# A change to a kernel

A Trainium2 kernel in Tile. Each change is traced through the code before it is run; then its result is given, and at the end why.

## The inputs

From the reference program:

~~~python
D_MODEL = 2048
BATCH = 1
SEQ = 256
DEPTH = 2
HEAD_DIM = 128
Q_BLOCK = 128
GRID_W = 64
ROPE_THETA = 10000.0
NORM_EPS = 1e-6
NEG_INF = -1e30
A_HEADS = 8
DILATED_BRANCHES = ((128, 1), (512, 4), (2048, 16))
B_Q_HEADS = 8
B_KV_HEADS = 2
B_GROUP = B_Q_HEADS // B_KV_HEADS
C_HEADS = 16
C_Q_RANK = 512
C_KV_RANK = 512
C_NOPE_DIM = 128
C_ROPE_DIM = 64
C_V_DIM = 128
D_FF = 5632
CONV_WIDTH = 3
A_QKV_COLS = 3 * A_HEADS * HEAD_DIM
B_Q_COLS = B_Q_HEADS * HEAD_DIM
B_KV_COLS = B_KV_HEADS * HEAD_DIM
IN0_COLS = A_QKV_COLS + B_Q_COLS + 2 * B_KV_COLS
MIX0_WIDTH = (A_HEADS + B_Q_HEADS) * HEAD_DIM
IN1_COLS = C_Q_RANK + C_KV_RANK + C_ROPE_DIM
MIX1_WIDTH = C_HEADS * C_V_DIM
kernel_name = 'hybrid_dilated_gqa_mla_convglu_encoder'
_drawn_inputs = setup_inputs
def setup_inputs(seed: int = 0) -> dict:
    key = jax.random.key(seed)
    ks = jax.random.split(key, 32)
    f32 = jnp.float32
    def w(k, shape, fan_in):
        return jax.random.normal(k, shape, f32) * fan_in ** -0.5
    def gain(k, n):
        return 1.0 + 0.02 * jax.random.normal(k, (n,), f32)
    return {
        'x': jax.random.normal(ks[0], (BATCH, SEQ, D_MODEL), f32),
        'l0_mix_pre': gain(ks[1], D_MODEL),
        'l0_w_in': w(ks[2], (D_MODEL, IN0_COLS), D_MODEL),
        'l0_q_norm': gain(ks[3], HEAD_DIM),
        'l0_k_norm': gain(ks[4], HEAD_DIM),
        'l0_w_out': w(ks[5], (MIX0_WIDTH, D_MODEL), MIX0_WIDTH),
        'l0_mix_post': gain(ks[6], D_MODEL),
        'l0_ffn_pre': gain(ks[7], D_MODEL),
        'l0_w_up': w(ks[8], (D_MODEL, 2 * D_FF), D_MODEL),
        'l0_conv_w': w(ks[9], (CONV_WIDTH, D_FF), CONV_WIDTH),
        'l0_conv_b': 0.02 * jax.random.normal(ks[10], (D_FF,), f32),
        'l0_w_down': w(ks[11], (D_FF, D_MODEL), D_FF),
        'l0_ffn_post': gain(ks[12], D_MODEL),
        'l1_mix_pre': gain(ks[13], D_MODEL),
        'l1_w_in': w(ks[14], (D_MODEL, IN1_COLS), D_MODEL),
        'l1_q_a_norm': gain(ks[15], C_Q_RANK),
        'l1_kv_a_norm': gain(ks[16], C_KV_RANK),
        'l1_w_uq': w(ks[17], (C_Q_RANK, C_HEADS * (C_NOPE_DIM + C_ROPE_DIM)), C_Q_RANK),
        'l1_w_ukv': w(ks[18], (C_KV_RANK, C_HEADS * (C_NOPE_DIM + C_V_DIM)), C_KV_RANK),
        'l1_w_out': w(ks[19], (MIX1_WIDTH, D_MODEL), MIX1_WIDTH),
        'l1_mix_post': gain(ks[20], D_MODEL),
        'l1_ffn_pre': gain(ks[21], D_MODEL),
        'l1_w_up': w(ks[22], (D_MODEL, 2 * D_FF), D_MODEL),
        'l1_conv_w': w(ks[23], (CONV_WIDTH, D_FF), CONV_WIDTH),
        'l1_conv_b': 0.02 * jax.random.normal(ks[24], (D_FF,), f32),
        'l1_w_down': w(ks[25], (D_FF, D_MODEL), D_FF),
        'l1_ffn_post': gain(ks[26], D_MODEL),
    }
def setup_inputs(seed=0):
    import zlib
    import numpy as np
    out = dict(_drawn_inputs(seed))
    spreads = {}
    factors = {'l0_q_norm': 5.985,
     'l0_k_norm': 5.957,
     'l0_mix_post': 2.918,
     'l0_ffn_pre': 3.306,
     'l0_conv_b': 4.57,
     'l0_ffn_post': 4.868,
     'l1_mix_pre': 4.84,
     'l1_q_a_norm': 8.0,
     'l1_kv_a_norm': 5.088,
     'l1_mix_post': 18.488,
     'l1_ffn_pre': 13.273,
     'l1_conv_b': 19.311,
     'l1_ffn_post': 29.014}
    for name, (base, spread) in spreads.items():
        noise = np.random.default_rng([zlib.crc32(name.encode()), seed]).standard_normal(out[name].shape)
        drawn = base * np.exp(spread * noise) if base else spread * noise
        out[name] = __import__('jax').numpy.asarray(drawn.astype(out[name].dtype))
    for name, factor in factors.items():
        out[name] = (out[name] * factor).astype(out[name].dtype)
    return out
~~~

## The kernel

This version passes the check below. Parts that the changes do not touch are left out, as marked.

~~~python
from collections import deque
from contextlib import ExitStack
import numpy as np
import concourse.bass as bass
import concourse.tile as tile
from concourse import mybir
F32 = mybir.dt.float32
F32R = mybir.dt.float32r
BF16 = mybir.dt.bfloat16
AF = mybir.ActivationFunctionType
ALU = mybir.AluOpType
AX = mybir.AxisListType
P = 128
T = 256
D = 2048
KD = D // P
DFF = 5632
KF = DFF // P
NFG = DFF // 512
HD = 128
EPS = 1e-6
NEG = -1e30
HOLD = 3
PARTED = 5
HELD = 5
EARLY = 4
LAGS = 3, 2, 1
XM = 0, 1, 3, 2
ROWS = 31, 31
PAIRS = 6
LEAD = 5, 1
def down_order(h):
    plain = [("plain", p, o) for o in range(2) for p in range(PAIRS, KF // 2)]
    out, plain = plain[:LEAD[h]], deque(plain[LEAD[h]:])
    for p in range(PAIRS):
        for j in (0, None, None, 1, None, 2, 3, None):
            out.append(plain.popleft() if j is None else ("seven", p, j))
    return out + list(plain)
class Seven:
    def __init__(self, a, b):
        self.srcs, self.raw = (a, b), None
    def load(self, model):
        if self.raw is None:
            self.raw = []
            for src, tag in zip(self.srcs, "ab"):
                raw = model.room.tile([P, 1024], F32, tag=f"seven_{tag}", name=f"seven_{tag}", bufs=1)
                model.nc.sync.dma_start(out=raw, in_=src)
                self.raw.append(raw)
    def step(self, model, j):
        a, b = self.raw
        return (a, a, b, self.t2)[j] if j else a
    def sums(self, model):
        nc = model.nc
        a, b = self.raw
        self.t2 = model.room.tile([P, 512], F32, tag="seven_t", name="seven_t", bufs=1)
        a0, a1, b0, b1 = a[:, :512], a[:, 512:], b[:, :512], b[:, 512:]
        for out, x, y in ((a0, b0, a0), (self.t2, b1, a0), (a1, a1, self.t2), (b0, b1, b0)):
            nc.vector.tensor_tensor(out=out, in0=x, in1=y, op=ALU.subtract)
G_NAMES = ["l0_mix_pre", "l0_ffn_pre", "l1_mix_pre", "l1_ffn_pre",
           "l0_conv_w", "l0_conv_b", "l1_conv_w", "l1_conv_b"]
G_COLS = [16] * 4 + [3 * KF, KF] * 2
G_AT = {n: sum(G_COLS[:i]) for i, n in enumerate(G_NAMES)}
G_ALL = sum(G_COLS)
class Model:
    def __init__(self, ctx, tc, a, out):
        self.tc, self.nc, self.a, self.out = tc, tc.nc, a, out
        self.soon, self.bg, self.running = [], deque(), []
        self.held = deque()
        self.gate, self.lead, self.led = (), None, 8
        pool = lambda name, **k: ctx.enter_context(tc.tile_pool(name=name, **k))
        self.const = pool("const", bufs=1)
        self.act = pool("act", bufs=1)
        self.wp = pool("wp", bufs=1)
        self.small = pool("small", bufs=2)
        self.ps = pool("ps", bufs=4, space=bass.MemoryType.PSUM)
    def now(self, gen, after=()):
        self.soon.append((gen, tuple(after)))
        return gen
    def later(self, gen, after=()):
        self.bg.append((gen, tuple(after)))
        return gen
    def alive(self, gen):
        return gen in self.running or any(g is gen for g, _ in self.soon) or any(g is gen for g, _ in self.bg)
    def ready(self, after):
        return not any(self.alive(g) for g in after)
    def tick(self, width=4):
        for item in list(self.soon):
            if self.ready(item[1]) and next(item[0], StopIteration) is StopIteration:
                self.soon.remove(item)
        while self.bg and len(self.running) < width and self.ready(self.bg[0][1]):
            self.running.append(self.bg.popleft()[0])
        for g in list(self.running):
            if next(g, StopIteration) is StopIteration:
                self.running.remove(g)
    def finish(self, gen):
        while self.alive(gen):
            self.tick()
    def drain(self):
        while self.soon or self.bg or self.running:
            self.tick()
    def plan(self, chunks):
        self.chunks = list(chunks)
        self.at = 0
        self.made = {}
        self.loaded = {}
        self.spot = {}
    def _load(self, i):
        if i >= len(self.chunks) or i in self.loaded or i < self.at or i in self.made:
            return
        if isinstance(self.chunks[i], tuple):
            self.chunks[i][0].load(self)
            self.loaded[i] = None
            return
        raw = self.wp.tile([P, 1024], F32, tag="raw", name="raw", bufs=4)
        self.nc.sync.dma_start(out=raw, in_=self.chunks[i])
        self.loaded[i] = raw
    def _split(self, i, parts=1, late=False):
# ... lines 118 to 120 left out
        raw = self.loaded.pop(i)
        seven, step = self.chunks[i] if raw is None else (None, 0)
        if seven:
            raw = seven.step(self, step)
        if i in self.spot:
            hi, lo = self.spot.pop(i)()
        else:
            hi = self.wp.tile([P, 1024], F32R, tag="whi", name="whi", bufs=PARTED)
            lo = self.wp.tile([P, 1024], F32R, tag="wlo", name="wlo", bufs=PARTED)
        n = raw.shape[-1] // parts
        def low(s=slice(0, 1024)):
            nc = self.nc
            nc.vector.tensor_tensor(out=lo[:, s], in0=raw[:, s], in1=hi[:, s].bitcast(F32), op=ALU.subtract)
        with self.behind(self.gate):
            for j in range(parts):
                s = slice(n * j, n * j + n)
                self.nc.scalar.copy(hi[:, s], raw[:, s])
                if not late:
                    low(s)
        if seven and step == 0:
            seven.sums(self)
        self.made[i] = (hi, lo)
        if late:
            return low
    def behind(self, instructions):
        stack = ExitStack()
        for ins in instructions:
            stack.enter_context(self.tc.issue_after(ins.ins))
        return stack
    def weights(self, upto=None):
        i = self.at
        if upto is None:
            upto = i + (2 if self.lead else 3)
            self.follow()
        for j in range(i, upto):
            self._split(j)
        for j in range(upto, i + 6):
            self._load(j) if j < upto + 4 else None
        self.at += 1
        return self.made.pop(i)
    def follow(self):
        if self.lead and not next(self.lead, False):
            self.lead, self.gate = None, ()
    def psum(self, tag, dtype=F32):
        return self.ps.tile([P, 512], dtype, tag=tag, name="ps", bufs=4)
    def warm(self, n):
        ps = self.psum("acc")
        for _ in range(n):
            self.tc.keep_in_program_order(
                self.nc.tensor.matmul(ps[:, :T], self.zeros[:, :P], self.zeros, start=True, stop=True))
    def acc(self, n):
        while self.held and sum(k for _, k in self.held) + n > 4:
            self.finish(self.held.popleft()[0])
        return [self.psum("acc") for _ in range(n)]
    def evac(self, gen, n, after=()):
        self.now(gen, after)
        self.held.append((gen, n))
        return gen
    def mm3(self, ps, lh, ll, rh, rl, start, stop):
        mm = self.nc.tensor.matmul
        mm(ps, lh, rh, start=start, stop=False)
        mm(ps, lh, rl, start=False, stop=False)
        return mm(ps, ll, rh, start=False, stop=stop)
    def proj_t(self, nk, x, tag, rows=0, opening=False):
        mm = self.nc.tensor.matmul
        out = self.opening(x) if opening else [self.psum(tag) for _ in range(4)]
        for c in range(EARLY if opening else 0, nk // 2):
            hi, lo = self.weights()
            for i in range(4):
                s = [slice(kk * 512 + i * P, kk * 512 + (i + 1) * P) for kk in range(2)]
                order = (0, 1, 2, 3) if 4 * c + i < rows else (0, 2, 1, 3)
                for n in order:
                    part, kk = divmod(n, 2)
                    k = 2 * c + kk
                    if part == 0:
                        mm(out[i], hi[:, s[kk]], x(k), start=k == 0, stop=False, skip_group_check=opening)
                    else:
                        mm(out[i][:, :T], lo[:, s[kk]], x(k)[:, :T], start=False, stop=k == nk - 1,
                           skip_group_check=opening)
            self.tick()
        return out
    def proj_tok(self, nk, x, order=None, before={}, hold=0):
        out = self.acc(2)
        order = order or list(range(nk))
        n = nk // 2
        def chunk(c, t, w):
            ts = slice(t * P, (t + 1) * P)
            for kk in range(2):
                k = 2 * c + kk
                s = slice(kk * 512, (kk + 1) * 512)
                xh, xl = x(order[k])
                ins = self.mm3(out[t], xh[:, ts], xl[:, ts], w[0][:, s], w[1][:, s], k == 0, k == nk - 1)
            return ins
        for c in range(n - hold):
            if c in before:
                before[c]()
            w = self.weights()
            for t in range(2):
                chunk(c, t, w)
            self.tick()
        if hold:
            last = self.at + hold
            ws = [self.weights(last) for _ in range(hold)]
            for i in range(EARLY):
                self._load(last + i)
            for i in range(EARLY - 1):
                self._split(last + i)
            for c in range(n - hold, n):
                chunk(c, 0, ws[c - n + hold])
            return out, [lambda c=c, w=w: chunk(c, 1, w) for c, w in zip(range(n - hold, n), ws)]
        return out
    def proj_pair(self, x):
        ps, = self.acc(1)
        v = ps.rearrange("p (i t) -> p i t", i=2)
        hi, lo = self.weights()
        for i in range(2):
            for k in range(4):
                s = slice(k * 256 + i * P, k * 256 + (i + 1) * P)
                xh, xl = x(k)
                self.mm3(v[:, i, :], hi[:, s], lo[:, s], xh, xl, k == 0, k == 3)
        self.tick()
        return v
    def turn(self, out, x):
        self.tc.keep_in_program_order(self.nc.tensor.transpose(out, x, self.ident_r))
    def turn_whole(self, out, x):
        self.tc.keep_in_program_order(self.nc.tensor.transpose(out, x, self.ident))
    def joined(self, sp, out, ps):
        b = sp.tile([P, T], F32, tag="half", name="half", bufs=2)
        self.nc.scalar.copy(b, ps[:, T:])
        self.nc.vector.tensor_tensor(out=out, in0=ps[:, :T], in1=b, op=ALU.add)
        return out
    def col(self, tag, n=1, bufs=2):
        return self.small.tile([P, n], F32, tag=tag, name=tag, bufs=bufs)
    def heron(self, s, v, r):
        nc = self.nc
        nc.vector.tensor_tensor(out=r, in0=s, in1=s, op=ALU.mult)
        nc.vector.tensor_tensor(out=r, in0=r, in1=v, op=ALU.add)
        nc.vector.reciprocal(out=r, in_=r)
        nc.vector.scalar_tensor_tensor(out=r, in0=s, scalar=2.0, in1=r, op0=ALU.mult, op1=ALU.mult)
    def rstd_over(self, ss, r, n, dim):
# ... lines 261 to 263 left out
        out = self.small.tile([P, 2, n], F32, tag=f"rr{n}", name="rr", bufs=4)
# ... lines 265 to 274 left out
    def square_sums(self, acc, x):
        junk = self.small.tile([P, 512], BF16, tag="junk", name="junk", bufs=1)
        self.nc.scalar.activation(junk[:, :x.shape[-1]], x, AF.Square, accum_out=acc)
    def table(self, f, x):
        self.nc.scalar.activation(self.spare, x, f)
    def pre_norm(self, sp=None):
        nc = self.nc
        yield
        ss = self.small.tile([P, 2, 4], F32, tag="ss", name="ss", bufs=2)
        for c in range(4):
            while self.led <= 2 * c:
                yield
            for t in range(2):
                with self.behind(self.gate if sp is not None else ()):
                    self.square_sums(ss[:, t, c:c + 1], self.x[c][:, t, :])
            yield
        tot, v, s = self.col("tot", 2), self.col("prev", 2), self.col("pres", 2)
        self.r = self.col("prer", 2)
        nc.vector.tensor_reduce(out=tot, in_=ss, op=ALU.add, axis=AX.X)
        nc.vector.tensor_scalar(out=v, in0=tot, scalar1=1.0 / D, scalar2=EPS, op0=ALU.mult, op1=ALU.add)
        nc.scalar.activation(s, v, AF.Sqrt)
        self.heron(s, v, self.r)
        yield
        if sp is not None:
            pb = self.psum("at")
            for t in range(2):
                nc.tensor.matmul(pb[:, t * P:(t + 1) * P], self.r[:, t:t + 1].broadcast_to([P, P]), self.ident,
                                 start=True, stop=True)
            self.rb = sp.tile([P, T], F32, tag="rb", name="rb", bufs=1)
            nc.vector.tensor_copy(self.rb, pb[:, :T])
    def gain(self, name, i=0):
        c = G_AT[name] + i
        return self.g[:, c:c + 1]
    def split(self, k, src, pre, s=slice(0, T)):
        nc = self.nc
        c, j = divmod(k, 4)
        if self.xhl[c] is None:
            self.xhl[c] = self.act.tile([P, 4, 2, T], F32R, tag=f"xm{XM[c]}", name=f"xhl{c}")
        xh, xl = self.xhl[c][:, j, 0, s], self.xhl[c][:, j, 1, s]
        return self.parted_by(xh, xl, src[:, s], self.gain(pre, k))
    def x_parts(self):
        x = self.xhl
        return lambda k: (x[k // 4][:, k % 4, 0, :], x[k // 4][:, k % 4, 1, :])
    def out_proj(self, nk, parts, post, pre, spots, order=None, before={}):
        nc = self.nc
        ss = self.small.tile([P, 2, 4], F32, tag="ss", name="ss", bufs=2)
        m, gains = [], []
        def gain_row(c):
            gains.append(self.gain_row(post, c))
        def scaled(c, t):
            return nc.vector.tensor_tensor(out=m[c][:, t, :], in0=ps[t], in1=gains[c], op=ALU.mult)
        gain_row(0)
        for c in range(3):
            gain_row(c + 1)
            ps = self.proj_tok(nk, parts, order, before if c == 0 else {})
            if c % 2 == 0:
                both = self.act.tile([P, 2, 2, 512], F32, tag=f"xm{XM[2 + c // 2]}", name=f"m{c}")
# ... lines 332 to 338 left out
        for i, spot in enumerate(spots):
            self.spot[self.at + nk // 2 + i] = spot
        ps, later = self.proj_tok(nk, parts, order, hold=HELD)
        self.crossing(m, part, ps, lambda t: scaled(3, t), later, pre)
    def gain_row(self, post, c):
        gb = self.small.tile([P, 512], F32, tag="gb", name="gb", bufs=2)
        self.nc.sync.dma_start(out=gb, in_=self.a["post"][post:post + 1, 512 * c:512 * c + 512].broadcast_to([P, 512]))
        return gb
    def three(self, ss):
        part = self.col("part", 2)
        self.nc.vector.tensor_reduce(out=part, in_=ss[:, :, 0:3], op=ALU.add, axis=AX.X)
        self.nc.vector.tensor_scalar(out=part, in0=part, scalar1=1.0 / D, scalar2=EPS, op0=ALU.mult, op1=ALU.add)
        return part
    def factor(self, t, sums, part):
        nc = self.nc
        cols = self.col("post", 4)
        acc, s, v, u = (cols[:, n:n + 1] for n in range(4))
        r = self.col("postr")
        self.square_sums(acc, sums)
        root = nc.scalar.activation(s, acc, AF.Sqrt, scale=1.0 / D, bias=part[:, t:t + 1])
        nc.vector.tensor_scalar(out=v, in0=acc, scalar1=1.0 / D, scalar2=part[:, t:t + 1],
                                op0=ALU.mult, op1=ALU.add)
        nc.vector.scalar_tensor_tensor(out=u, in0=s, scalar=s, in1=v, op0=ALU.mult, op1=ALU.add)
# ... lines 362 to 364 left out
    def crossing(self, m, part, ps, scaled3, later, pre):
        nc, base = self.nc, self.at
        r, tp = [], [None] * 8
        self.xhl = [None] * 4
        full = slice(0, 512)
        def add(c, t, s=full):
            x = self.x[c][:, t, s]
            return nc.vector.scalar_tensor_tensor(out=x, in0=m[c][:, t, s], scalar=r[t], in1=x,
                                                  op0=ALU.mult, op1=ALU.add)
        def turns(p, t):
            if tp[p] is None:
                tp[p] = self.psum("at").rearrange("p (i t) -> p i t", i=2)
            for i in range(2):
                k = 2 * p + i
                ins = nc.tensor.transpose(tp[p][:, i, t * P:(t + 1) * P],
                                          self.x[k // 4][:, t, (k % 4) * P:(k % 4 + 1) * P], self.ident)
            return ins
        def halves(p, t):
            for i in range(2):
                ins = self.split(2 * p + i, tp[p][:, i, :], pre, slice(t * P, t * P + P))
            return ins
        def whole(p, after=()):
            if p % 2 == 0:
                add(p // 2, 1)
            for t in range(2):
                turns(p, t)
            for i in range(2):
                h, l = self.split(2 * p + i, tp[p][:, i, :], pre)
            return l
        def rest():
            for p in range(EARLY + 3, 8):
                with self.behind(self.gate):
                    whole(p)
                self.led = p + 1
                yield True
        root, dve, col = self.factor(0, ps[0], part)
        r.append(col)
# ... lines 402 to 405 left out
        dve = add(1, 0)
        with self.behind([root]):
            low = self._split(base + EARLY - 1, late=True)
        pe = later[2]()
# ... lines 410 to 431 left out
        self.xin = base, pe, root, dve, low, add, turns, halves, whole, rest
    def opening(self, x):
        mm = self.nc.tensor.matmul
        base, pe, root, dve, wlo, add, turns, halves, whole, rest = self.xin
# ... lines 436 to 438 left out
        half = lambda a, t: a.rearrange("p (a t) -> p a t", a=2)[:, :, t * P:(t + 1) * P]
        def high(c, i, t):
            for kk in range(2):
                ins = mm(half(out[i], t), ws[c][0][:, cols(kk, i)], half(x(2 * c + kk), t),
                         start=c + kk + t == 0, stop=False, skip_group_check=True)
            return ins
        def low(c):
            for kk in range(2):
                for i in range(4):
                    ins = mm(out[i][:, :T], ws[c][1][:, cols(kk, i)], x(2 * c + kk)[:, :T],
                             start=False, stop=False, skip_group_check=True)
            return ins
        def order(step, *a):
            nonlocal pe
            with self.behind([pe]):
                pe = step(*a)
# ... lines 455 to 496 left out
        def factor(t, sums):
            r.append(self.factor(t, sums, part)[-1])
        def add(c, t, s):
            x = self.x[c][:, t, s]
            return nc.vector.scalar_tensor_tensor(out=x, in0=m[c][:, t, s], scalar=r[t], in1=x,
                                                  op0=ALU.mult, op1=ALU.add)
# ... lines 503 to 517 left out
        def turns(p, t):
            if t == 0:
                tp[p] = self.psum("at").rearrange("p (i t) -> p i t", i=2)
            for i in range(2):
                k = 2 * p + i
                nc.tensor.transpose(tp[p][:, i, t * P:(t + 1) * P],
                                    self.x[k // 4][:, t, (k % 4) * P:(k % 4 + 1) * P], self.ident)
# ... lines 525 to 553 left out
        def rest():
            for p in range(1, 8):
                with self.behind([last]):
                    pair(p)
                self.led = p + 1
                yield True
# ... lines 560 to 562 left out
    def attend(self, scores, sc, mask, v, v_gen, put, sp):
# ... lines 564 to 568 left out
        ps = self.psum("at").rearrange("p (i k) -> p i k", i=2)
# ... lines 570 to 575 left out
        p = sp.tile([P, 2, T], F32, tag="p", name="p", bufs=self.p_bufs)
# ... lines 577 to 600 left out
        pT = sp.tile([P, 2, 2, T], F32R, tag="pT", name="pT", bufs=2)
# ... lines 602 to 618 left out
        nc.vector.tensor_tensor(out=l, in0=po, in1=h.bitcast(F32), op=ALU.subtract)
    def parted(self, hi, lo, x):
        self.nc.scalar.copy(hi, x)
        self.nc.vector.tensor_tensor(out=lo, in0=x, in1=hi.bitcast(F32), op=ALU.subtract)
    def parted_by(self, hi, lo, x, r):
        h = self.nc.scalar.activation(hi, x, AF.Copy, scale=r)
        return h, self.nc.vector.scalar_tensor_tensor(out=lo, in0=x, scalar=r, in1=hi.bitcast(F32),
                                                      op0=ALU.mult, op1=ALU.subtract)
    def mixed(self, sp):
        oh = [sp.tile([P, 4, T], F32R, name=f"oh{i}") for i in range(4)]
        ol = [sp.tile([P, 4, T], F32R, name=f"ol{i}") for i in range(4)]
        return lambda h: (oh[h // 4][:, h % 4, :], ol[h // 4][:, h % 4, :])
    def turned(self, sp, ps, n, block, tab, put, scale=None):
        nc = self.nc
        whole = []
        for t in range(2):
            x = ps[t][:, :n * P]
            y = sp.tile([P, 512], F32, tag="y", name="y", bufs=4)[:, :n * P]
            z = sp.tile([P, 512], F32, tag="z", name="z", bufs=1)[:, :n * P]
# ... lines 638 to 640 left out
            def times(out, a, b):
                if scale is not None and scale.__code__.co_argcount == 1:
                    nc.vector.scalar_tensor_tensor(out=out, in0=a, scalar=scale(t), in1=b,
                                                   op0=ALU.mult, op1=ALU.mult)
                else:
                    nc.vector.tensor_tensor(out=out, in0=a, in1=b, op=ALU.mult)
# ... lines 647 to 669 left out
    def first_x(self, sp):
        xt = []
        def load(p):
            xt.append(sp.tile([P, 2, T], F32, tag=f"k{p % 4}", name="xt", bufs=1))
            self.nc.sync.dma_start(out=xt[p], in_=self.a["xt"][:, 2 * p:2 * p + 2, :])
        def pair(p):
            for j in range(2):
                self.split(2 * p + j, xt[p][:, j, :], "l0_mix_pre")
        def rest():
            for p in range(1, 8):
                pair(p)
                if p + 3 < 8:
                    load(p + 3)
                yield True
# ... lines 684 to 689 left out
    def mixer0(self, pre):
        nc, tc, a = self.nc, self.tc, self.a
        with tc.tile_pool(name="mix0", bufs=1) as sp:
            self.first_x(sp)
            self.ident = self.const.tile([P, P], F32, name="ident")
            nc.scalar.dma_start(out=self.ident, in_=a["ident"])
            self.ident_r = self.const.tile([P, P], F32R, name="ident_r")
# ... lines 697 to 700 left out
            table = lambda tag, name: sp.tile([P, 2, 2, 1, P], F32, tag=tag, name=name, bufs=1)
            tabA, tabB = [], [table("tab0", "tabB0"), table("tab1", "tabB1")]
            vB = sp.tile([P, 2, 2, 256], F32R, name="vB")
            kB = sp.tile([P, 2, 2, T], F32R, name="kB")
            def first_loads():
                for _ in range(5):
                    yield
                for c in range(4):
                    self.x[c] = self.act.tile([P, 2, 512], F32, name=f"x{c}")
                    nc.sync.dma_start(out=self.x[c], in_=a["x"][c])
                    if c == 1:
                        raw = table("tab2", "tabraw")
                        nc.sync.dma_start(out=raw, in_=a["ropeB"])
                        z = sp.tile([P, 512], F32, tag="z", name="z", bufs=1)
# ... lines 715 to 732 left out
            def head_rstd(ps, n, factor, put):
                ss = self.small.tile([P, 2, n], F32, tag=f"hs{n}", name="hs", bufs=2)
                for t in range(2):
                    for i in range(n):
                        self.square_sums(ss[:, t, i:i + 1], ps[t][:, i * P:(i + 1) * P])
                yield
                rr = self.rstd_over(ss, self.r, n, HD)
                if factor != 1.0:
                    nc.vector.tensor_scalar(out=rr, in0=rr, scalar1=factor, scalar2=None, op0=ALU.mult)
                put.append(rr)
            def evac_kvB(ps):
                for t in range(2):
                    self.parted_by(vB[:, 0, t, :], vB[:, 1, t, :], ps[t][:, 256:], self.r[:, t:t + 1])
                got = []
                yield from head_rstd(ps, 2, 1.0, got)
                yield from self.turned(sp, ps, 2, 32, tabB[1], lambda i: kB[:, i],
                                       lambda t, i: got[0][:, t, i:i + 1])
            def q_tiles():
                return [sp.tile([P, 2, T], F32R, tag=f"q{i}", name=f"q{i}", bufs=2) for i in range(4)]
            def evac_qB(ps, q, sc):
                yield from head_rstd(ps, 4, scale, sc)
                q += q_tiles()
                yield from self.turned(sp, ps, 4, 32, tabB[0], lambda i: q[i])
            def scores(q, k):
                def pairs(i):
                    bs = slice(i * P, (i + 1) * P)
                    return [(q[:, 0, bs], k[:, 0, :]), (q[:, 0, bs], k[:, 1, :]), (q[:, 1, bs], k[:, 0, :])]
                return pairs
            def headB(h, q, sc):
                kv = h // 4
                s = slice(kv * P, (kv + 1) * P)
                yield from self.attend(scores(q[h % 4], kB[:, kv]), sc[0][:, :, h % 4], None,
                                       lambda j: (vB[:, 0, j, s], vB[:, 1, j, s]), [kvB], o(8 + h), sp)
            def headA(h, q, k, v, v_gen, sc, mask):
                i = h % 4
                s = slice(i * P, (i + 1) * P)
                yield from self.attend(scores(q[i], k[i]), sc, mask[0], lambda j: (v[0][:, 0, j, s], v[0][:, 1, j, s]),
                                       v_gen, o(h), sp)
# ... lines 771 to 778 left out
            def evac_qA(ps, q, gi):
                if gi == 0:
                    mask.append(sp.tile([P, 2, T], F32, tag="tab1", name="mask", bufs=1))
                    nc.sync.dma_start(out=mask[0], in_=a["mask"])
                    nc.vector.tensor_scalar(out=scA, in0=self.r, scalar1=scale, scalar2=None, op0=ALU.mult)
                q += q_tiles()
                yield from self.turned(sp, ps, 4, 64, tabA[0], lambda i: q[i])
            def evac_kA(ps, k):
                k += [sp.tile([P, 2, T], F32R, tag=f"k{i}", name=f"k{i}", bufs=1) for i in range(4)]
                yield from self.turned(sp, ps, 4, 64, tabA[0], lambda i: k[i], lambda t: self.r[:, t:t + 1])
            def evac_vA(ps, v):
                v.append(sp.tile([P, 2, 2, 512], F32R, tag="v", name="v", bufs=1))
                for t in range(2):
                    self.parted_by(v[0][:, 0, t, :], v[0][:, 1, t, :], ps[t], self.r[:, t:t + 1])
                yield
# ... lines 794 to 801 left out
            pair = lambda tag, n: sp.tile([P, 2, 1024], F32R, tag=tag, name="ahead", bufs=n)
            halves = lambda a: (a[:, 0], a[:, 1])
            one = lambda: sp.tile([P, 1024], F32R, tag="pT", name="ahead", bufs=2)
            spots = [lambda: halves(pair("ahead", 1)), lambda: halves(pair("v", 1)), lambda: (one(), one())]
            return self.out_proj(KD, o, 0, pre, spots, list(range(8, 16)) + list(range(8)), {6: self.drain})
    def mixer1(self, pre):
        nc, tc, a = self.nc, self.tc, self.a
        with tc.tile_pool(name="mix1", bufs=1) as sp:
# ... lines 810 to 813 left out
            tab = sp.tile([P, 2, 2, 1, 64], F32, name="tabC")
            nc.sync.dma_start(out=tab, in_=a["ropeC"])
            cq = sp.tile([P, 4, 2, T], F32R, name="cq")
            ckv = sp.tile([P, 4, 2, T], F32R, name="ckv")
            kr = sp.tile([P, 2, T], F32R, name="kr")
            nc.vector.memset(kr[64:, 1, :].bitcast(F32), 0.0)
            def latent(ps, row, out):
                g = sp.tile([P, 512], F32, tag="grow", name="grow", bufs=1)
                nc.sync.dma_start(out=g, in_=a["lat"][row:row + 1, :].broadcast_to([P, 512]))
                ss = self.small.tile([P, 2, 1], F32, tag="ls", name="ls", bufs=2)
# ... lines 824 to 827 left out
                for t in range(2):
                    y = sp.tile([P, 512], F32, tag="y", name="y", bufs=2)
# ... lines 830 to 839 left out
            def rope(y, z, v, n):
                nc.vector.tensor_tensor(out=y, in0=v, in1=tab[:, :, 0].broadcast_to([P, 2, n, 64]), op=ALU.mult)
                for h in range(2):
                    d, f = slice(32 * h, 32 * h + 32), slice(32 - 32 * h, 64 - 32 * h)
                    nc.vector.tensor_tensor(out=z[:, :, :, d], in0=v[:, :, :, f],
                                            in1=tab[:, :, 1, :, d].broadcast_to([P, 2, n, 32]), op=ALU.mult)
                nc.vector.tensor_tensor(out=y, in0=y, in1=z, op=ALU.add)
            def rope_half(y, z, v, n, t):
                nc.vector.tensor_tensor(out=y, in0=v, in1=tab[:, t, 0].broadcast_to([P, n, 64]), op=ALU.mult)
                for h in range(2):
                    d, f = slice(32 * h, 32 * h + 32), slice(32 - 32 * h, 64 - 32 * h)
                    nc.vector.tensor_tensor(out=z[:, :, d], in0=v[:, :, f],
                                            in1=tab[:, t, 1, :, d].broadcast_to([P, n, 32]), op=ALU.mult)
                nc.vector.tensor_tensor(out=y, in0=y, in1=z, op=ALU.add)
            def room(tag, n):
                t = sp.tile([P, 512], F32, tag=tag, name=tag, bufs=2 if tag == "y" else 1)
                return t[:, :2 * n * 64].rearrange("p (t h f) -> p t h f", t=2, f=64)
            def proj_kr():
                ps, = self.acc(1)
                hi, lo = self.weights()
                for k in range(KD):
                    s = slice(k * 64, (k + 1) * 64)
                    xhl = xs[k // 4][:, k % 4].rearrange("p a t -> p (a t)")
                    nc.tensor.matmul(ps[:64], hi[:, s], xhl, start=k == 0, stop=False)
                    nc.tensor.matmul(ps[:64, :T], lo[:, s], xhl[:, :T], start=False, stop=k == KD - 1)
                self.tick()
                return ps
            def evac_kr(ps):
                k, y, z = (room(tag, 1) for tag in ("grow", "y", "z"))
                raw = sp.tile([P, 512], F32, tag="p", name="raw", bufs=self.p_bufs)[:64]
                nc.scalar.copy(raw[:, T:], ps[:64, T:])
                nc.vector.tensor_tensor(out=raw[:, :T], in0=ps[:64, :T], in1=raw[:, T:], op=ALU.add)
                yield
                v = self.psum("at")[:, :2 * 64].rearrange("p (t f) -> p t f", t=2)
                for t in range(2):
                    nc.tensor.transpose(v[:, t, :], raw[:, t * P:(t + 1) * P], self.ident[:64, :64])
                hl = sp.tile([P, 2, 512], F32R, tag="hl", name="hl", bufs=2)
                tok = hl[:, 0, :].rearrange("p (t a b f) -> p t a b f", t=2, a=2, b=2)
                for t in range(2):
                    nc.scalar.activation(k[:, t, 0, :], v[:, t, :], AF.Copy, scale=self.r[:, t:t + 1])
                rope(y, z, k, 1)
                for b in range(2):
                    self.parted(tok[:, :, 0, b, :], tok[:, :, 1, b, :], y[:, :, 0, :])
                yield
                pt = self.psum("at", F32R).rearrange("p (a t) -> p a t", a=2)
                for b in range(2):
                    for t in range(2):
# ... lines 887 to 889 left out
            def evac_qr(ps, qr):
                tok = []
                for t in range(2):
                    y, z = (sp.tile([P, 512], F32, tag=tag, name=tag, bufs=2 if tag == "y" else 1).rearrange(
                        "p (h f) -> p h f", f=64) for tag in ("y", "z"))
                    tok.append(sp.tile([P, 8, 2, 64], F32R, tag="hl", name="hl", bufs=2))
# ... lines 896 to 898 left out
                for h in range(4):
                    if h % 2 == 0:
                        qr.append(sp.tile([P, 4, T], F32R, tag="qr", name="qr", bufs=3))
                    pt = self.psum("at", F32R).rearrange("p (i t) -> p i t", i=2)
                    for i in range(2):
                        for t in range(2):
# ... lines 905 to 909 left out
            norm = self.now(self.pre_norm())
            evq = self.evac(latent(self.proj_tok(KD, x), 0, cq), 2, (norm,))
            evkv = self.evac(latent(self.proj_tok(KD, x), 1, ckv), 2, (evq,))
            evkr = self.evac(evac_kr(proj_kr()), 1, (evkv,))
            part = lambda c: (lambda k: (c[:, k, 0, :], c[:, k, 1, :]))
            heads = []
            for p in range(8):
# ... lines 917 to 922 left out
                def evac_qk(w, src, qk=qk, p=p):
                    if not qk:
                        qk.append(self.act.tile([P, 2, 2, 2, T], F32R, tag=f"xm{p % 4}", name="qk"))
                    self.parted(qk[0][:, src, :, 0, :], qk[0][:, src, :, 1, :], w)
                    yield
                def evac_v(ps, v=v):
                    v.append(sp.tile([P, 2, 2, 512], F32R, tag="v", name="v", bufs=2))
                    for t in range(2):
                        self.parted(v[0][:, 0, t, :], v[0][:, 1, t, :], ps[t])
                    yield
# ... lines 933 to 936 left out
                def head(h, qk=qk, v=v, qr=qr, v_gen=v_gen):
                    i = h % 2
                    def scores(b):
                        bs = slice(b * P, (b + 1) * P)
                        qt, kt = qk[0][:, 0, i], qk[0][:, 1, i]
                        qrt = qr[h % 8 // 4][:, h % 4, bs]
                        return [(qt[:, 0, bs], kt[:, 0, :]), (qt[:, 0, bs], kt[:, 1, :]), (qt[:, 1, bs], kt[:, 0, :]),
                                (qrt, kr[:, 0, :]), (qrt, kr[:, 1, :])]
                    s = slice(h % 4 * P, h % 4 * P + P)
                    yield from self.attend(scores, scale, None, lambda j: (v[0][:, 0, j, s], v[0][:, 1, j, s]),
                                           v_gen, o(h), sp)
                new = [self.later(head(h), (evkr, evqr, eq, ek)) for h in (2 * p, 2 * p + 1)]
# ... lines 949 to 952 left out
            two = lambda: halves(sp.tile([P, 2, 1024], F32R, tag="v", name="ahead", bufs=2))
            one = lambda: sp.tile([P, 1024], F32R, tag="pT", name="ahead", bufs=2)
            return self.out_proj(KD, o, 2, pre, [two, two, lambda: (one(), one())], None, {6: self.drain})
    def ffn(self, layer, pre):
        nc, tc = self.nc, self.tc
        with tc.tile_pool(name=f"ffn{layer}", bufs=1) as sp:
            self.room = sp
            xs = self.xhl
            x = lambda k: xs[k // 4][:, k % 4].rearrange("p a t -> p (a t)")
            gh = [sp.tile([P, 4, T], F32R, name=f"gh{i}") for i in range(NFG)]
            gl = [sp.tile([P, 4, T], F32R, name=f"gl{i}") for i in range(NFG)]
            cw = lambda j, c: self.gain(f"l{layer}_conv_w", j * KF + c)
            norm = self.now(self.pre_norm(sp))
            for gi in range(NFG):
                pg = self.proj_t(KD, x, "acc", ROWS[layer] if gi == 0 else 0, gi == 0)
                self.finish(norm)
                act = []
                for i in range(4):
                    c = 4 * gi + i
                    g = self.joined(sp, sp.tile([P, T], F32, tag="g", name="g", bufs=2), pg[i])
                    y = sp.tile([P, T], F32, tag="yf", name="yf", bufs=4)
                    nc.vector.tensor_tensor(out=g, in0=g, in1=self.rb, op=ALU.mult)
                    nc.scalar.activation(y, g, AF.Identity, scale=cw(1, c), bias=self.gain(f"l{layer}_conv_b", c))
                    nc.vector.scalar_tensor_tensor(out=y[:, 1:], in0=g[:, :T - 1], scalar=cw(0, c), in1=y[:, 1:],
                                                   op0=ALU.mult, op1=ALU.add)
                    nc.vector.scalar_tensor_tensor(out=y[:, :T - 1], in0=g[:, 1:], scalar=cw(2, c),
                                                   in1=y[:, :T - 1], op0=ALU.mult, op1=ALU.add)
                    nc.scalar.activation(y, y, AF.Gelu)
                    act.append(y)
                pv = self.proj_t(KD, x, "at")
                for i in range(4):
                    u = self.joined(sp, sp.tile([P, T], F32, tag="u", name="u", bufs=2), pv[i])
                    nc.vector.tensor_tensor(out=u, in0=u, in1=self.rb, op=ALU.mult)
                    nc.vector.tensor_tensor(out=u, in0=u, in1=act[i], op=ALU.mult)
                    self.parted(gh[gi][:, i, :], gl[gi][:, i, :], u)
            self.down(gh, gl, 2 * layer + 1, pre)
    def down(self, gh, gl, post, pre):
        nc = self.nc
        add = lambda out, a, b, op=ALU.add: nc.vector.tensor_tensor(out=out, in0=a, in1=b, op=op)
        mm = nc.tensor.matmul
        ss = self.small.tile([P, 2, 4], F32, tag="ss", name="ss", bufs=2)
        seven, m, gains = [], [], []
        def sums():
            for i in range(PAIRS // 2):
                tmp = self.act.tile([P, 2, 1024], F32, tag="xm3", name="sums")
# ... lines 998 to 1007 left out
                seven.append(self.act.tile([P, 2, 4, 2, P], F32R, tag=f"xm{i}", name=f"seven{i}"))
                self.parted(seven[i][:, :, :, 0, :], seven[i][:, :, :, 1, :], s)
                yield
        def tokens(k, t):
            return tuple(g[k // 4][:, k % 4, t * P:(t + 1) * P] for g in (gh, gl))
        def summed(p, n):
            return tuple(seven[p // 2][:, p % 2, n, i, :] for i in range(2))
        def operands(kind, p, j, t):
            if kind == "plain":
                return [(2 * j + t, lambda k=2 * p + i: tokens(k, t), i) for i in range(2)]
            if t:
                return []
            return [[(4, lambda: tokens(2 * p, 0), 0), (0, lambda: tokens(2 * p + 1, 0), 1)],
                    [(5, lambda: summed(p, 0), 0), (1, lambda: tokens(2 * p + 1, 1), 1)],
                    [(7, lambda: summed(p, 2), 0), (2, lambda: summed(p, 3), 1)],
                    [(6, lambda: summed(p, 1), 0)]][j]
        def added(h, at):
            p1, p5, p6, p7 = at
            x = m[h]
            nc.scalar.copy(x[:, 0, 0], p1)
            add(x[:, 1, 0], p6, x[:, 0, 0])
            yield
            add(x[:, 0, 1], p7, x[:, 1, 0])
            add(x[:, 1, 0], p5, x[:, 1, 0])
            yield
            add(x[:, 1, 1], p5, x[:, 0, 1])
            yield
        def total(h, o, t):
            x = m[h][:, o, t]
            add(x, banks[2 * o + t], x)
            return x
        def scaled(h, o, t):
            x = m[h][:, o, t]
            add(x, x, gains[2 * h + o], ALU.mult)
        def done(h, o, first=None):
            if first:
                yield from first
            for t in range(2):
                self.square_sums(ss[:, t, 2 * h + o:2 * h + o + 1], total(h, o, t))
                yield
                scaled(h, o, t)
                yield
# ... lines 1050 to 1052 left out
        for h in range(2):
            items = down_order(h)
            units = [n for n, item in enumerate(items) if item[0] == "seven"]
            if h == 0:
                gains.append(self.gain_row(post, 1))
            n = len(items) - (HOLD if h else 0)
            todo = [(i, t) for i in range(n) for t in range(2)] + \
                [(i, t) for t in range(2) for i in range(n, len(items))]
# ... lines 1061 to 1065 left out
            used = deque(enumerate(used))
            banks = self.acc(4)
            def products(i, t, w):
                group = []
                while used and used[0][1][:2] == (i, t):
                    q, (_, _, b, x, blk) = used.popleft()
                    group.append((banks[b], *x(), slice(512 * blk, 512 * blk + 512), q == first[b], q == last[b]))
                for bank, xh, xl, c, start, _ in group:
                    mm(bank, xh, w[0][:, c], start=start, stop=False)
                    mm(bank, xl, w[0][:, c], start=False, stop=False)
                for bank, xh, _, c, _, stop in group:
                    mm(bank, xh, w[1][:, c], start=False, stop=stop)
            for i in range(n):
                if i == units[0]:
                    banks += [self.psum("at") for _ in range(4)]
                w = self.weights()
                while items[i][0] == "seven" and len(seven) <= items[i][1] // 2:
                    self.tick()
                for t in range(2):
                    products(i, t, w)
                self.tick()
                if i == units[-1]:
                    m.append(self.act.tile([P, 2, 2, 512], F32, tag="xm2" if h else "xm3", name=f"m{h}"))
# ... lines 1089 to 1105 left out
    def run(self):
# ... lines 1107 to 1109 left out
        self.g = self.const.tile([P, G_ALL], F32, name="gains")
        nc.scalar.dma_start(out=self.g, in_=a["gains"])
        one = self.small.tile([P, 2], F32, name="one", bufs=1)
# ... lines 1113 to 1115 left out
        self.zeros = self.const.tile([P, T], BF16, name="zeros")
# ... lines 1117 to 1128 left out
        def down(w):
            items = []
            for h in range(2):
                pairs = [Seven(w[2 * h, p], w[2 * h + 1, p]) for p in range(PAIRS)]
                items += [w[2 * h + j, p] if kind == "plain" else (pairs[p], j) for kind, p, j in down_order(h)]
            return items
# ... lines 1135 to 1145 left out
def _tiled(w, n=512):
    k, m = w.shape
    b = 1024 // n
    w = w.reshape(k // (b * P), b, P, m // n, n).transpose(3, 0, 2, 1, 4)
    return np.ascontiguousarray(w).reshape(m // n, k // (b * P), P, 1024)
def _rope(pos, dim):
    inv = np.float32(10000.0) ** (-np.arange(0, dim, 2, dtype=np.float32) / np.float32(dim))
    ang = pos.astype(np.float32)[:, None] * inv.astype(np.float32)[None, :]
    c, s = np.cos(ang).astype(np.float32), np.sin(ang).astype(np.float32)
    return np.stack([np.concatenate([c, c], axis=1), np.concatenate([-s, s], axis=1)], axis=1)
def _consts():
    pos = np.arange(T)
    by_token = lambda t: t.reshape(2, P, 2, 1, -1).transpose(1, 0, 2, 3, 4)
    ropeB = np.concatenate([_rope(pos // 64, HD // 2), _rope(pos % 64, HD // 2)], axis=2)
    d = np.abs(pos[:, None] - pos[None, :])
    count = sum(((d % dil == 0) & (d <= dil * (win // (2 * dil)))).astype(int)
                for win, dil in ((128, 1), (512, 4), (2048, 16)))
    mask = np.where(count > 0, np.log(np.maximum(count, 1)), NEG).astype(np.float32)
    return {"ropeA": by_token(_rope(pos, HD)), "ropeB": by_token(ropeB), "ropeC": by_token(_rope(pos, 64)),
            "mask": mask.reshape(2, P, T).transpose(1, 0, 2), "ident": np.eye(P, dtype=np.float32)}
def kernel(**inp):
# ... lines 1167 to 1193 left out
    aps = {k[3:]: nc.dram_tensor(k, v.shape, mybir.dt.from_np(v.dtype), kind="ExternalInput").ap()
           for k, v in arr.items()}
    out = nc.dram_tensor("out_x", (2, P, D), F32, kind="ExternalOutput").ap().rearrange("t p f -> p t f")
# ... lines 1197 to 1201 left out
~~~

## The check

Each version is built for the chip and then run in the instruction-level simulator with its race detector on. The run must end, and the outputs must be finite and agree with the reference within bounds. A version can fail by a data race, a semaphore race, a deadlock, NaN or inf, wrong values, a read of memory that it has not written, or a refusal by the build. The simulator fills memory that was never written with NaN and refuses most reads of bytes that still belong to an earlier tile. Tile gives a tile its slot at its first write; tiles of one tag take their slots in the order in which the code first writes them, while other ready work may be reordered; a deadlock over slots is found when the kernel is built. The race detector takes semaphore waits and drains, with what follows from them, as order. Queue order serves between TensorE's matmuls and transposes, except in the row-tile case below; on another engine it does not order a compute instruction's write after an earlier compute instruction's read, whatever the distance. It also counts as data races, when nothing orders them, two engines on one PSUM bank and 32-partition quadrant, reads included; two matmuls from different row tiles of one tiling mode into one bank and quadrant; and two Pool instructions in which different Q7 cores both read or both write the same 16 partitions, the cores being counted from each operand's start partition. A wait on an engine's compute instruction covers its earlier compute instructions. Most reads of SBUF or PSUM bytes last written under another tensor's name are refused, padding included.

## Change 1, to the kernel above

~~~diff
--- before.py
+++ after.py
@@ -181,7 +181,7 @@
         mm(ps, lh, rh, start=start, stop=False)
         mm(ps, lh, rl, start=False, stop=False)
         return mm(ps, ll, rh, start=False, stop=stop)
-    def proj_t(self, nk, x, tag, rows=0, opening=False):
+    def proj_t(self, nk, x, tag, rows=0, opening=False, after=None):
         mm = self.nc.tensor.matmul
         out = self.opening(x) if opening else [self.psum(tag) for _ in range(4)]
         for c in range(EARLY if opening else 0, nk // 2):
@@ -193,10 +193,14 @@
                     part, kk = divmod(n, 2)
                     k = 2 * c + kk
                     if part == 0:
-                        mm(out[i], hi[:, s[kk]], x(k), start=k == 0, stop=False, skip_group_check=opening)
+                        ins = mm(out[i], hi[:, s[kk]], x(k), start=k == 0, stop=False, skip_group_check=opening)
                     else:
-                        mm(out[i][:, :T], lo[:, s[kk]], x(k)[:, :T], start=False, stop=k == nk - 1,
-                           skip_group_check=opening)
+                        ins = mm(out[i][:, :T], lo[:, s[kk]], x(k)[:, :T], start=False, stop=k == nk - 1,
+                                 skip_group_check=opening)
+            if c == 0 and after:
+                with self.behind([ins]):
+                    self.spread(self.room)
+                after()
             self.tick()
         return out
     def proj_tok(self, nk, x, order=None, before={}, hold=0):
@@ -294,14 +298,14 @@
         nc.vector.tensor_scalar(out=v, in0=tot, scalar1=1.0 / D, scalar2=EPS, op0=ALU.mult, op1=ALU.add)
         nc.scalar.activation(s, v, AF.Sqrt)
         self.heron(s, v, self.r)
-        yield
-        if sp is not None:
-            pb = self.psum("at")
-            for t in range(2):
-                nc.tensor.matmul(pb[:, t * P:(t + 1) * P], self.r[:, t:t + 1].broadcast_to([P, P]), self.ident,
-                                 start=True, stop=True)
-            self.rb = sp.tile([P, T], F32, tag="rb", name="rb", bufs=1)
-            nc.vector.tensor_copy(self.rb, pb[:, :T])
+    def spread(self, sp):
+        nc = self.nc
+        pb = self.psum("at")
+        for t in range(2):
+            nc.tensor.matmul(pb[:, t * P:(t + 1) * P], self.r[:, t:t + 1].broadcast_to([P, P]), self.ident,
+                             start=True, stop=True)
+        self.rb = sp.tile([P, T], F32, tag="rb", name="rb", bufs=1)
+        nc.vector.tensor_copy(self.rb, pb[:, :T])
     def gain(self, name, i=0):
         c = G_AT[name] + i
         return self.g[:, c:c + 1]
@@ -967,19 +971,22 @@
                 pg = self.proj_t(KD, x, "acc", ROWS[layer] if gi == 0 else 0, gi == 0)
                 self.finish(norm)
                 act = []
-                for i in range(4):
-                    c = 4 * gi + i
-                    g = self.joined(sp, sp.tile([P, T], F32, tag="g", name="g", bufs=2), pg[i])
-                    y = sp.tile([P, T], F32, tag="yf", name="yf", bufs=4)
-                    nc.vector.tensor_tensor(out=g, in0=g, in1=self.rb, op=ALU.mult)
-                    nc.scalar.activation(y, g, AF.Identity, scale=cw(1, c), bias=self.gain(f"l{layer}_conv_b", c))
-                    nc.vector.scalar_tensor_tensor(out=y[:, 1:], in0=g[:, :T - 1], scalar=cw(0, c), in1=y[:, 1:],
-                                                   op0=ALU.mult, op1=ALU.add)
-                    nc.vector.scalar_tensor_tensor(out=y[:, :T - 1], in0=g[:, 1:], scalar=cw(2, c),
-                                                   in1=y[:, :T - 1], op0=ALU.mult, op1=ALU.add)
-                    nc.scalar.activation(y, y, AF.Gelu)
-                    act.append(y)
-                pv = self.proj_t(KD, x, "at")
+                def gates(gi=gi, pg=pg, act=act):
+                    for i in range(4):
+                        c = 4 * gi + i
+                        g = self.joined(sp, sp.tile([P, T], F32, tag="g", name="g", bufs=2), pg[i])
+                        y = sp.tile([P, T], F32, tag="yf", name="yf", bufs=4)
+                        nc.vector.tensor_tensor(out=g, in0=g, in1=self.rb, op=ALU.mult)
+                        nc.scalar.activation(y, g, AF.Identity, scale=cw(1, c), bias=self.gain(f"l{layer}_conv_b", c))
+                        nc.vector.scalar_tensor_tensor(out=y[:, 1:], in0=g[:, :T - 1], scalar=cw(0, c), in1=y[:, 1:],
+                                                       op0=ALU.mult, op1=ALU.add)
+                        nc.vector.scalar_tensor_tensor(out=y[:, :T - 1], in0=g[:, 1:], scalar=cw(2, c),
+                                                       in1=y[:, :T - 1], op0=ALU.mult, op1=ALU.add)
+                        nc.scalar.activation(y, y, AF.Gelu)
+                        act.append(y)
+                if gi:
+                    gates()
+                pv = self.proj_t(KD, x, "at", after=None if gi else gates)
                 for i in range(4):
                     u = self.joined(sp, sp.tile([P, T], F32, tag="u", name="u", bufs=2), pv[i])
                     nc.vector.tensor_tensor(out=u, in0=u, in1=self.rb, op=ALU.mult)
~~~

### Trace

1. The diff, hunk by hunk.
   - `proj_t` gains `after=None`.
   - In its loop, every matmul's result is now kept in `ins`. At `c == 0` with `after` set, it calls `self.spread(self.room)` inside `self.behind([ins])`, then `after()`. This touches PSUM tag `at` (4 bufs), SBUF tag `rb`, and whatever `after` touches.
   - `pre_norm` loses its last `yield` and the block that makes `self.rb`. That block becomes `spread(sp)`: one `at` bank, two fp32 matmuls into `pb[:, 0:128]` and `pb[:, 128:256]`, and a VectorE copy into `rb` [128, 256].
   - In `ffn`, the gate loop becomes the closure `gates`, using tags `g` (2), `half` (2), `yf` (4) and PSUM `acc` (4). For `gi > 0` it runs before `pv`. For `gi == 0` it runs inside `pv`'s `proj_t`, after chunk 0.

2. Is `pre_norm` still sound? It keeps its earlier `yield`s, so it is still a generator. Its last work is `self.heron(s, v, self.r)`. `self.finish(norm)` runs after `pg` and before `pv`, so `self.r` is traced before `spread` reads it. `led` handling is unchanged: `while self.led <= 2 * c: yield`. `mixer1` calls `pre_norm()` without `sp` and never made `rb`, so nothing is lost there. This closes.

3. Are names and operands legal? `self.room = sp` is set at the top of `ffn`, so `spread(self.room)` uses this layer's pool. The `pb` matmuls have the same operands as before: `self.r[:, t:t + 1].broadcast_to([P, P])` and `self.ident`, 128 columns each, inside one 2 KiB bank. Both have `start=True`. The second clears the bank's `has_written` bits but not its data, and nothing accumulates later, so both halves survive. `ins.ins` exists on a matmul result, as `behind` uses it elsewhere. `gates` binds `gi`, `pg` and `act` by default arguments, and `act.append` fills the list that the later `act[i]` reads. This closes.

4. PSUM at `gi == 0`, in trace order. `psum` makes every tile with `bufs=4`, and there are two tags, `acc` and `at`. Four banks each fill all eight.
   - `pg` holds its four `acc` banks until `gates` has read them.
   - `out = [self.psum(tag) for _ in range(4)]` names pv0..pv3 with tag `at`.
   - At c = 0, i = 0, n = 0: `mm(out[0], hi, x(0), start=True)` first writes pv0. i = 1, 2, 3 first write pv1, pv2, pv3. All four `at` slots are now owned by pv tiles.
   - Then `pb = self.psum("at")` is a fifth `at` tile. Its first matmul needs one of the four slots back.

5. When does pv0 give its bank back? Its accessors are the matmuls of c = 0..7, then `joined(sp, u, pv[0])`, which reads `ps[:, T:]` on ScalarE and `ps[:, :T]` on VectorE. The same holds for pv1..pv3 with i = 1..3. So `pb` cannot be written before the `u` stage's `joined` for at least one pv tile.

   Does that alone hang? The scheduler may move other ready work past a blocked instruction. The matmuls of c = 1..7 and the weight splits do not name `rb` or `pb`. The NoSync edge from `behind([ins])` only puts `pb`'s matmuls after chunk 0's last matmul, not the reverse. `joined` itself does not read `rb`; only the multiply after it does. On these facts alone, `pb` could be scheduled late, after pv0 is evacuated. The question remains whether `joined` on pv0 can run while `gates` is blocked on `rb`.

6. `gates` by hand with `rb` unavailable. `joined` does `b = sp.tile(..., tag="half", bufs=2)`, `nc.scalar.copy(b, ps[:, T:])`, then `tensor_tensor(out=out, in0=ps[:, :T], in1=b)`.
   - i = 0: b0 takes half slot 0, g0 takes g slot 0. b0 is released after g0's add. `tensor_tensor(out=g, in0=g, in1=self.rb)` on g0 is blocked: `rb` is written only by `nc.vector.tensor_copy(self.rb, pb[:, :T])`.
   - i = 1: b1 takes half slot 1, g1 takes g slot 1, and b1 is released. The multiply on g1 is blocked.
   - i = 2: b2 is copied into half slot 0. Its add writes g2, a third `g` tile with `bufs=2`, so it needs g0's release. g0's readers are the `rb` multiply, the Identity activation and the two `scalar_tensor_tensor`s, all behind `rb`. The add is blocked, and b2 stays live.
   - i = 3: b3 is copied into half slot 1. Its add writes g3 and needs another `g` tile's release. It is blocked, and b3 stays live.

7. The `u` stage, i = 0: `self.joined(sp, sp.tile(..., tag="u", bufs=2), pv[0])` needs b4, a fifth `half` tile. Tiles of one tag are first written in code order, and `gates` was traced at c = 0, well before the `u` loop. So b4 follows b2 and b3, and needs b2's slot. b2 is released only by the add that writes g2. Could the scheduler give b4 a slot before b2? The order within a tag forbids it. Could b2 wait unwritten and leave the slot to b4? The same order forbids it.

8. The cycle is closed:
   - `pb` waits for an `at` slot, so for a pv tile's `joined`.
   - That `joined` waits for b4 (or a later `half` tile, for pv1..pv3), so for b2's release.
   - b2's release waits for the add into g2, so for g0's release.
   - g0's release waits for the multiply by `rb`.
   - `rb` waits for `pb`.

   No member is a matter of timing. Reordering cannot break it, because every edge is a data dependence or a slot of an exhausted tag, and the slots of a tag go in code order. The first FFN of layer 0 already has it.

9. Was the edge absent before? The removed block took its `at` bank in `pre_norm`. `self.finish(norm)` made sure that it and its reader `tensor_copy` were emitted before `pv` named any tile. `pb` then came ahead of pv0..pv3 in the tag's order and was released by a copy that needs nothing from pv. In the new code that order is reversed.

10. Remaining places. For `gi > 0`, `gates()` runs before `pv` and `rb` exists, so the old order holds. The `yf` tag has 4 bufs for four live `y` tiles, and the `u` stage reads them only after their own `gates`. `rb` has one buffer per layer pool and is written once. The left-out `opening` and `rest` lines may use `at` as well, but they can only add users of that tag and cannot free a pv slot early. `_split`'s left-out lines do not bear on the cycle either. No read of unwritten data is reached, since every consumer of `rb` is traced after `spread`.

11. Weighing. Values, access legality and name lifetimes are sound. The one fault is the fifth `at` tile placed while four accumulating `at` tiles are live, tied to their evacuation through the `g` and `half` tags. It is certain on every schedule, and slot deadlocks are found while building, before any numeric result. The forecast is a deadlock.

Verdict before the run: it deadlocks (chance of passing: 3 in 100).

### Result

The version deadlocked.

~~~text
DeadlockException: Deadlock detected!
Tile gb_8930 (needed by I-8931, InstDMACopy from kernel.py::349) is waiting for a slot of tag 'gb' (without tag= or offset=, a tile's tag is its name) of pool 'small' (bufs=2); all of that tag's slots are held by gb_8020, gb_8022.
Tile seven_a_8202 (needed by I-8203, InstDMACopy from kernel.py::47) is waiting for a slot of tag 'seven_a' (without tag= or offset=, a tile's tag is its name) of pool 'ffn0' (bufs=1); all of that tag's slots are held by seven_a_8032.
Tile seven_b_8204 (needed by I-8205, InstDMACopy from kernel.py::47) is waiting for a slot of tag 'seven_b' (without tag= or offset=, a tile's tag is its name) of pool 'ffn0' (bufs=1); all of that tag's slots are held by seven_b_8034.
Tile g_3493 (needed by I-3496, InstTensorTensor from kernel.py::254) is waiting for a slot of tag 'g' (without tag= or offset=, a tile's tag is its name) of pool 'ffn0' (bufs=2); all of that tag's slots are held by g_3473, g_3483.
Tile ps_3468 (needed by I-3469, InstMatmult from kernel.py::305) is waiting for a slot of tag 'at' of pool 'ps' (bufs=4); all of that tag's slots are held by ps_3442, ps_3443, ps_3444, ps_3445.
Tile half_3668 (needed by I-3669, InstTensorCopy from kernel.py::253) is waiting for a slot of tag 'half' (without tag= or offset=, a tile's tag is its name) of pool 'ffn0' (bufs=2); all of that tag's slots are held by half_3494, half_3504.
Tile whi_3769 (needed by I-3771, InstTensorCopy from kernel.py::137) is waiting for a slot of tag 'whi' (without tag= or offset=, a tile's tag is its name) of pool 'wp' (bufs=5); all of that tag's slots are held by whi_3623, whi_3645, whi_3703, whi_3725, whi_3747.
Tile ps_3701 (needed by I-3717, InstMatmult from kernel.py::196) is waiting for a slot of tag 'acc' of pool 'ps' (bufs=4); all of that tag's slots are held by ps_3142, ps_3143, ps_3699, ps_3700.
[cut]
~~~

## Trying a fix

Steps 4 to 8 found it: ps_3468 is `pb`, held off tag 'at' by ps_3442 to ps_3445, pv's banks; g_3493 and half_3668 close the cycle through g_3473, g_3483, half_3494 and half_3504. `pb` needs a bank freed without `rb`: 'acc', after `joined` on `pg[0]`.

~~~diff
--- before.py
+++ after.py
@@ -301,5 +301,5 @@
     def spread(self, sp):
         nc = self.nc
-        pb = self.psum("at")
+        pb = self.psum("acc")
         for t in range(2):
             nc.tensor.matmul(pb[:, t * P:(t + 1) * P], self.r[:, t:t + 1].broadcast_to([P, P]), self.ident,
~~~

`pb` becomes the fifth 'acc' tile, after the four of `pg`. The copy and add of `joined` on `pg[0]` use free `half` and `g` slots and need no `rb`, so one bank returns. `rb` then frees the `g` slots, and both `pg` and `pb` are released before the next group needs four banks. The risk is that `pb` is traced before those last readers of `pg[0]`, or that a left-out line orders them; neither looks likely. Chance of passing: 89 in 100.

The patched version passed the check.

The pass confirms that `pb` can take an `acc` bank, though `spread` is traced before `joined` on `pg[0]`. The forecast called that order unlikely, but the printed code has it, since `self.spread(self.room)` stands before `after()`; it does no harm, because that `joined` does not depend on `pb`. The patched version was not run on a chip. The one-line patch cures the fault and keeps `spread` behind chunk 0 of `pv`. It gives up some independence: `pb` now waits for a bank of `pg` and shares `acc` with the next group. No other printed place needs mending.

## Why change 1 failed

The case is decided by the rule stated with the check: tiles of one tag are first written in code order, and a full tag waits for a release. The kernel before the change was protected because `pre_norm` named its bank and `self.finish(norm)` made sure that the block was complete before `pv` had any tile. In the patched version a release that serves `pb`, by `joined` on `pg[0]`, needs nothing made from `rb`.

On a chip. The build stops while the instructions are being ordered, so no program exists and nothing reaches a chip.

The trace in hindsight. The forecast was right. Steps 4 to 8 decided it, above all step 7, which tied the `u` stage to the `half` tag.

Step 7, "needs b2's slot", is too narrow: a release of b2 or b3 would serve, and the message shows both still held. Step 6, "so it needs g0's release", is likewise too narrow: g0 or g1 would serve, and both are held. Step 8 repeats both narrow claims. The cycle stands, since both g tiles await `rb` and g3 follows g2.

Step 10 spoke of the left-out `opening` and `rest` lines; the verdict did not need them. The pass of the patched version, which moves `pb` alone to the other tag, bears out that its place in `at` was the fault.

To carry over. When a tile's first write is moved after other tiles of its tag have filled every slot, check that at least one of them can be released without what the moved tile produces. If the release of every one depends on it, through data or through another full tag, the build deadlocks.
